# A change to a kernel

A Trainium2 kernel in raw Bass. Each change is traced through the code before it is run; then its result is given, and at the end why.

## The inputs

From the reference program:

~~~python
D_MODEL = 1024
BATCH = 1
SEQ = 256
DEPTH = 1
N_MEM = 256
EPS = 1e-6
MLSTM_HEADS = 4
MLSTM_HEAD_DIM = D_MODEL // MLSTM_HEADS
MLSTM_DIM = MLSTM_HEADS * MLSTM_HEAD_DIM
MLSTM_CHUNK = 128
CONV_WIDTH = 4
SGU_GROUPS = 8
SGU_GROUP_DIM = D_MODEL // SGU_GROUPS
SGU_DIM = SGU_GROUPS * SGU_GROUP_DIM
SGU_CHUNK = 128
N_BRANCH = 2
IN_WIDTHS = (2 * MLSTM_DIM, MLSTM_DIM, MLSTM_DIM, MLSTM_HEADS, MLSTM_HEADS, SGU_DIM, SGU_DIM, N_BRANCH * D_MODEL)
IN_DIM = sum(IN_WIDTHS)
SPLIT_POINTS = tuple(int(s) for s in np.cumsum(IN_WIDTHS)[:-1])
XATTN_HEADS = 4
XATTN_HEAD_DIM = D_MODEL // XATTN_HEADS
XATTN_DIM = XATTN_HEADS * XATTN_HEAD_DIM
MOE_GROUPS = 4
EXPERTS_PER_GROUP = 8
N_EXPERTS = MOE_GROUPS * EXPERTS_PER_GROUP
MOE_TOPK = 2
EXPERT_FF = D_MODEL // 2
MOE_BLOCK = 128
GRID_W = 64
CTX_LEN = 256
D_HYENA = 512
HYENA_ORDER = 2
FILTER_EMB = 33
FILTER_WIDTH = 64
FILTER_TARGET = 1e-2
FAST_DECAY_PCT = 0.3
SLOW_DECAY_PCT = 1.5
N_HEADS = 4
HEAD_DIM = 64
def setup_inputs(seed=0):
    out = dict(first_inputs(seed))
    for name, value in second_inputs(seed + 1).items():
        if name != "x":
            out[name + "_2"] = value
    return out
def setup_inputs(seed=0):
    import zlib
    import numpy as np
    out = dict(_drawn_inputs(seed))
    spreads = {}
    factors = {'norm_mix_g': 3.42,
     'b_gate': 8.0,
     'conv_b': 48.899,
     'mh_norm_g': 4.691,
     'sgu_norm_g': 5.064,
     'b_s': 4.104,
     'norm_x_g': 7.07,
     'norm_mem_g': 8.0,
     'b_rg': 64.0,
     'b_re': 37.744,
     'norm_f_g': 8.532,
     'b_ada_2': 3.325,
     'g_mix_post_2': 34.407,
     'g_ffn_pre_2': 2.725,
     'g_ffn_post_2': 36.074,
     'hy_conv_b_2': 28.69,
     'hy_f_b1_2': 18.183,
     'hy_f_b2_2': 19.125,
     'hy_f_b3_2': 4.639,
     'hy_f_freq_2': 25.343,
     'lambda_q1_2': 3.177,
     'lambda_k1_2': 170.824,
     'att_subln_g_2': 39.624,
     'norm_moe_g': 8.0,
     'w_rg': 3.051,
     'w_re': 3.004,
     'w1': 2.82,
     'g_mix_pre_2': 2.772,
     'hy_f_w1_2': 3.161,
     'hy_f_w2_2': 2.89,
     'hy_f_w3_2': 3.025,
     'lambda_q2_2': 8.0,
     'lambda_k2_2': 64.0}
    for name, (base, spread) in spreads.items():
        noise = np.random.default_rng([zlib.crc32(name.encode()), seed]).standard_normal(out[name].shape)
        drawn = base * np.exp(spread * noise) if base else spread * noise
        out[name] = __import__('jax').numpy.asarray(drawn.astype(out[name].dtype))
    for name, factor in factors.items():
        out[name] = (out[name] * factor).astype(out[name].dtype)
    return out
~~~

## The kernel

This version passes the check below. Parts that the changes do not touch are left out, as marked.

~~~python
from collections import deque
from contextlib import ExitStack
import concourse.bass as bass
from concourse import mybir
ALU = mybir.AluOpType
ACT = mybir.ActivationFunctionType
AX_X = mybir.AxisListType.X
F32 = mybir.dt.float32
F32R = mybir.dt.float32r
I32 = mybir.dt.int32
P = 128
D = 1024
KD = D // P
N = 256
NT = N // P
# ... lines 16 to 81 left out
    before = len(units)
# ... lines 83 to 102 left out
def two_blocks(nc, w, out):
# ... lines 104 to 119 left out
    with ExitStack() as ctx:
        def sb(name, shape, dt=F32):
            return ctx.enter_context(nc.sbuf_tensor(name, shape, dt))
        def sem(name):
            return ctx.enter_context(nc.semaphore(name))
# ... lines 125 to 130 left out
        arena, arena_parts = both("arena", [P, 16384])
        actT, actT_parts = both("actT", [P, KD, N])
        rows = sb("rows", [P, 4, D])
        ident = sb("ident", [P, P])
        ones = sb("ones", [P, P])
        before = sb("before", [P, P])
# ... lines 137 to 153 left out
        pick = sb("pick", [P, 2])
        gsc = sb("gsc", [P, 3, KD])
        rope = sb("rope", [P, 2, NT, 64])
        count_i = sb("count_i", [1, 1], I32)
        lam = sb("lam", [P, 4, 64])
        subg = sb("subg", [P, DV])
        fcol = sb("fcol", [64, 4])
        PS = [ctx.enter_context(nc.psum_tensor(f"bank{b}", [P, 512], F32)) for b in range(8)]
        def at(o, n):
            return arena[:, o:o + n]
        def tiles(o, t, n):
            return arena[:, o:o + t * n].rearrange("p (t n) -> p t n", t=t)
        qkT = tiles(0, 16, N)
        hq = arena[:, 0:2048].rearrange("p (h t n) -> p h t n", h=H, t=NT)
        wsT = tiles(2048, SG, P)
        V = tiles(4096, NT, D)
        OG = tiles(6144, NT, D)
        U = tiles(8192, NT, D)
        SV = tiles(10240, NT, D)
        G = tiles(12288, NT, 2 * D)
        COMB = tiles(12288, NT, D)
        hat0 = tiles(12288, NT, D)
        E = work[:, 0:384]
        PR = work[:, 384:768]
        memhat = tiles(4096, NT, D)
        kT2 = tiles(0, KD, N)
        V2 = tiles(2048, NT, D)
        hat2 = tiles(14336, NT, D)
        qT2 = tiles(4096, KD, N)
        pXs = [tiles(8192, NT, N), work[:, 0:512].rearrange("p (t n) -> p t n", t=NT)]
        pXT = tiles(8704, NT, N)
        hat3 = tiles(0, NT, D)
        rt = arena[:, 2048:4096]
        selB = arena[:, 3584:3840].rearrange("p (t c) -> p t c", t=NT)
        gateB = arena[:, 3840:4096].rearrange("p (t c) -> p t c", t=NT)
        selT = arena_parts[:, 4608:4864]
        xgT = arena[:, 5120:6144].rearrange("p (k b c) -> p k b c", b=2, k=KD)
        h13 = arena[:, 6144:7168].rearrange("p (b f) -> p b f", b=2)
        silT = arena[:, 7168:7680].rearrange("p (b k c) -> p b k c", b=2, k=KF)
# ... lines 193 to 198 stand in the diff
        hatH = tiles(0, NT, D)
        hF = tiles(12288, NT, 4 * DHY)
        spectra = hF.rearrange("p f (o i c) -> p f o i c", o=2, i=2)
        decay = tiles(9216, NT, DHY)
        fw3 = arena[0:65, 10240:12288]
        Kall = tiles(4096, 4, DHY)
        Vall = tiles(6144, 4, DHY)
        Q = tiles(8192, NT, DHY)
        qT4 = tiles(8192, H, N)
        kT4 = tiles(4096, H, 512)
        uT = tiles(0, 12, N)
        UT = tiles(9216, NT, 3 * DHY)
        Yre = tiles(0, NT, DHY)
        Yim = tiles(1024, NT, DHY)
        Ytmp = tiles(2048, NT, DHY)
        Z = tiles(3072, NT, DHY)
        G2 = tiles(12288, NT, 2 * D)
        P12 = actT[:].rearrange("p k n -> p (k n)").rearrange("p (b i n) -> p b i n", b=2, i=2)
        aT = arena[:, 9216:10240].rearrange("p (b j n) -> p b j n", b=2, j=4)
        O = tiles(2048, NT, DHY)
        Oc = tiles(3072, NT, DHY)
        comb2 = tiles(5120, NT, D)
        hat1 = tiles(5120, NT, D)
        mixed = tiles(0, NT, D)
        ffT = tiles(4096, FC, N)
        ffs = tiles(9728, 2, 512)
        def high_place(p):
            return ring_parts[:, p // 4, 1024 * (p % 4):1024 * (p % 4 + 1)]
        def split_tiles(high, low, k=KD):
            return [arena_parts[:, o:o + k * N].rearrange("p (k n) -> p k n", k=k) for o in (high, low)]
        mix_parts = split_tiles(14336, 12288)
        gate_parts = [split_tiles(2048, 4096)[0], actT_parts]
        mem_parts = [split_tiles(4096, 8192)[0], actT_parts]
        comb_parts = split_tiles(10240, 6144)
        x_parts = [split_tiles(6144, 8192)[0], actT_parts]
        o_parts = x_parts
        ctx_parts = [actT_parts, split_tiles(0, 10240)[1]]
        hT_place = AT[SLOT["hT"]]
        hT_parts = [ring_parts[:, hT_place, o:o + KD * N].rearrange("p (k n) -> p k n", k=KD) for o in (0, KD * N)]
# ... lines 238 to 242 left out
        ff_parts = split_tiles(2048, 12288)
        def ff_high(f):
            if f < 8:
                return arena_parts[:, f * N:(f + 1) * N]
            if f < 14:
                return arena_parts[:, 10752 + (f - 8) * N:10752 + (f - 7) * N]
            return arena_parts[:, 14336 + (f - 14) * N:14336 + (f - 13) * N]
        def ff_low(f):
            return arena_parts[:, 4096 + f * N:4096 + (f + 1) * N]
        ended = tiles(2048, NT, D)
        EARLY = 2
        hidden_tok = tiles(4096, 2 * EARLY, 256)
        featT = work[0:33, 0:N]
        fw1 = work[0:33, 256:320]
        fw2 = work[0:64, 320:384]
        hid1 = work[0:64, 384:640]
        hid65 = work[0:65, 384:640]
        hidt = arena[0:64, 13312:13568]
        def ada_parts(j):
            base = 3072 if j < 4 else 12288 if j < 7 else 9216
            return at(base + 512 * (j % 2), 512)
        bank_full = [sem(f"bank_full{b}") for b in range(8)]
        POOL_LOWS = range(4, 24)
        part_read = sem("part_read")
        high_ready, low_ready = sem("high_ready"), sem("low_ready")
        act_high, act_low = sem("act_high"), sem("act_low")
        hidden_high, hidden_low = sem("hidden_high"), sem("hidden_low")
        early_high, early_low = sem("early_high"), sem("early_low")
        bank_free = [sem(f"bank_free{b}") for b in range(8)]
        unit_loaded = [sem(f"unit_loaded{r}") for r in range(R + 1)]
        first_piece = [sem(f"first_piece{q}") for q in range(4)]
        act_chain, dve_chain, pool_chain = sem("act_chain"), sem("dve_chain"), sem("pool_chain")
        s = {}
        for name in ("E_ready G_ready O_rms On_ready SVn_ready Y_ready Z_ready a_ready choice_ready "
                     "comb2_ready comb_ready consts count_ready gmoe_in ctx_in decay_cols dexp dmax down filt_arg "
                     "filt_in squared hid_ones fw3_in filt_sin gate_rows hF_ready h_rms if_ready lam_dot lam_exp lam_in mem_in "
                     "misc_in norm_hat norm_rms out_stored p_ready qk_ready order_ready pick_ready G2_ready O_ms O_clamped rope_done rope_in "
                     "route_exp route_in rows1_in rows2_in rows_g rowsh_in rowsp_in sheet1_in sheet2_in silu_c "
                     "gut_silu dft_in pool_low upped wroute_in x0_in x1_in x_new xexp xmax ").split():
# ... lines 282 to 288 stand in the diff
        moe = moe_sems("moe")
        block = ctx.enter_context(nc.Block())
        ORDER = (0, 1, 3, 4, 2, 5)
        def moe_slot(u):
            n = ORDER.index(u)
            return R if n == R - 1 else (N_BEFORE + FREED[min(n, R - 1)]) % R
        def reach(eng, which, value):
            if not (isinstance(value, int) and value == 0):
                eng.wait_ge(which, value)
        def pass_program(eng, settle, step, alone, **loop):
            step(0, 0, False, True)
            with nc.Fori(1, PAIRS - 1, engines=[eng.engine], **loop) as i:
                step(i, 2 * i, True, True)
            eng.wait_ge(s["count_ready"], 1)
            most = eng.value_load(count_i[0:1, 0:1], min_val=0, max_val=N)
            step(PAIRS - 1, NE - 2, True, False)
            with eng.If(most > C):
                settle(1)
                with eng.Fori(1, PASSES) as p:
                    with eng.Fori(0, PAIRS) as i:
                        alone(p * PAIRS + i, p * NE + 2 * i)
                settle(PASSES)
        def chained(eng, chain):
            count = {}
            def did(ins, on=None, hold=True):
                which, value = on if isinstance(on, tuple) else (chain if on is None else on, None)
                ins.then_inc(which, 1)
                if value is None:
                    value = count[id(which)] = count.get(id(which), 0) + 1
                if hold:
                    eng.wait_ge(which, value)
            return did
        JOB = {}
        SPLIT = []
        PART_END = []
        UNIT_END = {}
        def full(eng, name):
            b, n = JOB[name]
            eng.wait_ge(bank_full[b], n + 1)
            return PS[b]
# ... lines 329 to 337 left out
        def _(pe):
# ... lines 339 to 341 left out
            def take(name, bank=None):
# ... lines 343 to 350 left out
                return PS[b]
# ... lines 352 to 408 left out
            def split_quarter(name, q, acts, jobs, kn=KD, banks=None):
# ... lines 410 to 414 left out
                for job, places in jobs:
                    mm = three_terms(PS[JOB[job][0]], places, q, acts, wts, kn)
# ... lines 417 to 436 left out
            def turn_block(name, src, t, g):
                ps = take(name)
                for j in range(4):
                    mm = pe.transpose(ps[:, j * P:(j + 1) * P], src[:, t, (4 * g + j) * P:(4 * g + j + 1) * P], ident[:])
# ... lines 441 to 447 left out
            def stay_busy(n):
                for _ in range(n):
                    pe.transpose(PS[7][:, 0:P], ident[:], ident[:])
# ... lines 451 to 455 left out
            give("sheet1", pe.transpose(ps[:, 0:S1_ROWS], sheet[0:S1_ROWS, :], ident[0:S1_ROWS, 0:S1_ROWS]))
# ... lines 457 to 480 left out
            for j in range(4):
# ... lines 482 to 490 left out
                if j == 2:
                    emptied(pe, "iftok")
                    ps = take("if")
                    for g in range(2):
                        for t in range(NT):
                            mm = pe.transpose(ps[0:H, g * N + t * P:g * N + (t + 1) * P],
                                              stat[:, 8 + t * 2 * H + g * H:8 + t * 2 * H + (g + 1) * H], ident[:])
# ... lines 498 to 502 left out
            give("sheet2", pe.transpose(ps[:, 0:S2_ROWS], sheet[0:S2_ROWS, :], ident[0:S2_ROWS, 0:S2_ROWS]))
            pe.wait_ge(s["gate_rows"], 3)
            ps = take("ifcols")
            for i, src in enumerate((rows[0:H, 3, 0:N], rows[0:H, 3, N:2 * N])):
                for t in range(NT):
                    mm = pe.transpose(ps[:, (2 * i + t) * H:(2 * i + t + 1) * H], src[:, t * P:(t + 1) * P], ident[0:H, 0:H])
            give("ifcols", mm)
            def scores(h):
                ps = take(f"mrow{h}")
                give(f"mrow{h}", pe.matmul(ps[:, 0:N], ident[0:H, h:h + 1].broadcast_to([H, P]), rows[0:H, 3, 2 * N:3 * N],
# ... lines 513 to 521 left out
            def weighted(h):
# ... lines 523 to 525 left out
                for t in range(NT):
                    ps = take(f"num{h}{t}")
                    for c0, c1, rhs in ((0, DH, None), (DH, DH + 1, ones[:, 0:1])):
# ... lines 529 to 555 left out
            for i in range(2):
                ps = take(f"ws{i}")
                for j in range(4):
                    mm = pe.transpose(ps[:, j * P:(j + 1) * P], ws[:, 4 * i + j, :], ident[:])
# ... lines 560 to 588 left out
            def split_tile(name, acts, t):
                take(f"{name}_{t}")
                for q in range(4):
                    if t == 0:
                        quarter_ready(name, q)
                    mm = three_terms(PS[JOB[f"{name}_{t}"][0]], [(0, 512, t, 0)], q, acts, weights(name, q, KD), KD)
# ... lines 595 to 632 left out
            def weights_turned(h):
                pe.wait_ge(s["p_ready"], 2 * (h + 1))
                ps = take(f"xpT{h}")
                for m in range(NT):
                    for t in range(NT):
                        mm = pe.transpose(ps[:, m * N + t * P:m * N + (t + 1) * P], pXs[h % 2][:, t, m * P:(m + 1) * P], ident[:])
# ... lines 639 to 676 left out
                ps = take(f"spec{o}{part}{f}", bank)
                for t in range(NT):
                    mm = pe.matmul(ps[:], tab[:, t, f * P:(f + 1) * P], hF[:, t, (2 * o + part) * 512:(2 * o + part + 1) * 512],
                                   start=(t == 0), stop=(t == 1))
                give(f"spec{o}{part}{f}", mm)
            def tile_logits(t):
                emptied(pe, f"moeT{2 * t}", f"moeT{2 * t + 1}")
                ps = PS[JOB["logits"][0]]
                for k in range(KD):
                    mm = pe.matmul(ps[:, t * 36:t * 36 + 36], actT[:, k, t * P:(t + 1) * P], wroute[:, k, :],
                                   start=(k == 0), stop=(k == KD - 1))
                return mm
            moeT = [f"moeT{i}" for i in range(4)]
            turn(moeT, hat3, hats=8, tiles_of=(0,))
            spectrum(0)
            pe.wait_ge(s["wroute_in"], 64)
            take("logits")
            tile_logits(0)
            turn(moeT, hat3, hats=8, tiles_of=(1,))
            spectrum(1)
            give("logits", tile_logits(1))
            for n in (2, 3):
                spectrum(n)
            spectrum(4, 4)
            pe.wait_ge(s["choice_ready"], 1)
            chosen = rt[:, 512:576].rearrange("p (t e) -> p t e", t=NT)
            ps = take("rank")
            pe.matmul(ps[:, 0:NE], before[:], chosen[:, 0, :], start=True, stop=True)
            pe.matmul(ps[:, NE:2 * NE], ones[:], chosen[:, 0, :], start=True, stop=False)
            pe.matmul(ps[:, NE:2 * NE], before[:], chosen[:, 1, :], start=False, stop=True)
            pe.matmul(ps[:, 2 * NE:3 * NE], ones[:], chosen[:, 0, :], start=True, stop=False)
            mm = pe.matmul(ps[:, 2 * NE:3 * NE], ones[:], chosen[:, 1, :], start=False, stop=True)
            give("rank", mm)
            spectrum(5, 5)
            def banks_free(*banks):
                for b in banks:
                    pe.wait_ge(bank_free[b], uses[b])
            banks_free(*[b for b in range(4) if b != JOB["rank"][0]])
            def gather(n, half):
# ... lines 716 to 721 stand in the diff
                                       selB[:, t, :], start=(t == 0), stop=(t == NT - 1))
                mm.then_inc(moe["gathered"], 1)
            def slots_turned(n):
# ... lines 725 to 733 stand in the diff
                return ring[:, moe_slot(u), :]
            def up(n, j):
                w1u = loaded(n, 3 * j).rearrange("p (k f) -> p k f", k=KD)
                w3u = loaded(n, 3 * j + 1).rearrange("p (k f) -> p k f", k=KD)
                reach(pe, moe["xg"], 2 * n + 2)
                reach(pe, moe["h13"], 2 * n + j)
                for k in range(KD):
                    pe.matmul(PS[2][0:C, :], xgT[:, k, j, :], w1u[:, k, :], start=(k == 0), stop=(k == KD - 1))
                    mm = pe.matmul(PS[2][C:2 * C, :], xgT[:, k, j, :], w3u[:, k, :], start=(k == 0), stop=(k == KD - 1))
                mm.then_inc(moe["upped"], 1)
            def turned(n, j):
                reach(pe, moe["h13"], 2 * n + j + 1)
                reach(pe, moe["hid"], 2 * n + j)
                for k in range(KF):
                    mm = pe.transpose(PS[3][:, k * P:(k + 1) * P], h13[:, j, k * P:(k + 1) * P], ident[:])
                mm.then_inc(moe["turned"], 1)
            def down(n):
                w2u = [loaded(n, 3 * j + 2).rearrange("p (k n) -> p k n", k=KF) for j in range(2)]
                reach(pe, moe["hid"], 2 * n + 2)
                for half in range(2):
                    reach(pe, moe[f"low{half}"], n)
                    for k in range(KF):
                        for j in range(2):
                            mm = pe.matmul(PS[4 + half][j * C:(j + 1) * C, :], hidT[:, j, k, :],
                                           w2u[j][:, k, half * 512:(half + 1) * 512], start=(k == 0), stop=(k == KF - 1),
# ... lines 759 to 765 stand in the diff
                    reach(pe, moe["acc"], 4 * n + max(2 * half + t - 1, 0))
                    for part in range(2):
                        mm = pe.matmul(PS[6 + t][:, :], selT[:, t * P:(t + 1) * P], yB[part][:, half * 512:(half + 1) * 512],
                                       start=(part == 0), stop=(part == 1))
                    mm.then_inc(moe["scattered"], 1)
            def step(n, col, after, before):
                up(n, 0)
                if after:
                    scatter(n - 1, 0)
                else:
                    spectrum(7, 7)
                slots_turned(n)
                turned(n, 0)
                if after:
                    scatter(n - 1, 1)
                up(n, 1)
                if before:
                    gather(n + 1, 0)
                turned(n, 1)
                if before:
                    gather(n + 1, 1)
                down(n)
                if not after:
                    banks_free(6, 7)
                if not before:
                    scatter(n, 0)
                    scatter(n, 1)
            def alone(n, col):
                gather(n, 0)
                gather(n, 1)
                up(n, 0)
                slots_turned(n)
                turned(n, 0)
                up(n, 1)
                turned(n, 1)
                down(n)
                scatter(n, 0)
                scatter(n, 1)
            def settle(passes):
                pe.wait_ge(moe["gt"], PAIRS * passes)
# ... lines 806 to 815 left out
            for q in range(2):
                quarter_high("p4x", q)
                for job, places in p4c:
                    three_terms(PS[JOB[job][0]], places, q, ctx_parts, weights("p4x", q, KD), KD, HIGH_WEIGHTS)
            for q in range(2):
                quarter_low("p4x", q)
                for job, places in p4c:
                    mm = three_terms(PS[JOB[job][0]], places, q, ctx_parts, weights("p4x", q, KD), KD, LOW_WEIGHTS)
# ... lines 824 to 838 left out
            for t in range(NT):
                for i in range(3):
                    ps = take(f"utok{t}{i}")
                    for j in range(4):
                        mm = pe.transpose(ps[:, j * P:(j + 1) * P], uT[:, 4 * i + j, t * P:(t + 1) * P], ident[:])
# ... lines 844 to 887 left out
            for t in range(NT):
                ps = bank(f"zT{t}")
                for j in range(4):
                    mm = pe.transpose(ps[:, j * P:(j + 1) * P], Z[:, t, j * P:(j + 1) * P], ident[:])
                give(f"zT{t}", mm)
            pe.wait_ge(s["rope_done"], 4)
            for t in range(NT):
                ps = bank(f"qT{t}")
                for h in range(H):
                    mm = pe.transpose(ps[:, h * P:(h + 1) * P], Q[:, t, h * P:(h + 1) * P], ident[:])
                give(f"qT{t}", mm)
            filler("p6", 2)
            for t in range(4):
                ps = bank(f"kT{t}")
                for h in range(H):
                    mm = pe.transpose(ps[:, h * P:(h + 1) * P], Kall[:, t, h * P:(h + 1) * P], ident[:])
# ... lines 904 to 912 left out
            def turned_weights(n):
                pe.wait_ge(s["a_ready"], n + 1)
                ps = take(f"aT{n}", 4)
                for j in range(4):
                    mm = pe.transpose(ps[:, j * P:(j + 1) * P], P12[:, n % 2, 0, j * P:(j + 1) * P], ident[:])
# ... lines 918 to 944 left out
            def heads_turned(q):
                if q == 3:
                    pe.wait_ge(s["On_ready"], 8)
                    for t in range(NT):
                        ps = take(f"oT{t}")
                        for j in range(4):
                            mm = pe.transpose(ps[:, j * P:(j + 1) * P], O[:, t, j * P:(j + 1) * P], ident[:])
# ... lines 952 to 959 left out
            for q in range(4):
                quarter_ready("attup", q)
                for job, places in wide[0:2]:
                    mm = three_terms(PS[JOB[job][0]], places, q, oT_parts, weights("attup", q, 4), 4)
                    if q == 3:
                        give(job, mm)
            for job, places in wide[2:4]:
                take(job)
                for q in range(4):
                    mm = three_terms(PS[JOB[job][0]], places, q, oT_parts, weights("attup", q, 4), 4)
# ... lines 970 to 978 left out
            def mixed_out(t, j, q, terms):
                return three_terms(PS[JOB[f"mo{j}_{t}"][0]], [(0, 512, t, 0)], q, comb2T_parts, weights(f"mo{j}", q, KD), KD, terms)
# ... lines 981 to 1010 left out
            def first_units(t, q, j, terms):
                return three_terms(PS[JOB[f"gut{j}_{t}"][0]], [(0, 512, t, 0)], q, ff_parts, weights(f"gu{j}", q, KD), KD, terms)
# ... lines 1013 to 1034 left out
            def hidden_turned(j):
                emptied(pe, f"gut{j}_0", f"gut{j}_1")
                ps = take(f"guT{j}")
                for c in range(2):
                    for t in range(NT):
                        mm = pe.transpose(ps[:, c * N + t * P:c * N + (t + 1) * P], hidden_tok[:, 2 * j + t, c * P:(c + 1) * P], ident[:])
                give(f"guT{j}", mm)
            for j in range(EARLY, FC // 2):
                if EARLY < j <= 2 * EARLY:
                    hidden_turned(j - EARLY - 1)
                split_product(f"gu{j}", ff_parts, [(f"{nm}{j}", [(c * N, N, None, 256 * i + c * P) for c in range(2)])
                                                   for i, nm in enumerate(("gate", "up"))])
# ... lines 1047 to 1077 left out
        def _(dve):
# ... lines 1079 to 1132 left out
            did(dve.tensor_reduce(pick[:], ident[:].rearrange("p (g r) -> p r g", g=4)[:, 0:2, :], AX_X, ALU.add), s["pick_ready"])
# ... lines 1134 to 1137 left out
            did(dve.tensor_copy(cols1[:], PS[JOB["sheet1"][0]][:, 0:S1_ROWS]), free("sheet1"))
# ... lines 1139 to 1174 left out
            did(dve.tensor_tensor_scan(t1, ones[0:H, 0:1].broadcast_to([H, N]), t2, 0.0, ALU.mult, ALU.add))
# ... lines 1176 to 1183 left out
            did(dve.tensor_copy(cols2[:], PS[JOB["sheet2"][0]][:, 0:S2_ROWS]), free("sheet2"))
# ... lines 1185 to 1460 left out
                dve.wait_ge(s["route_exp"], 2)
                did(dve.tensor_reduce(sg, eg, AX_X, ALU.add))
                did(dve.tensor_scalar(gate1, dv, 1.0, None, ALU.add))
                did(dve.tensor_tensor(gate1, gate1, sg, ALU.mult))
                did(dve.reciprocal(gate1, gate1))
                did(dve.tensor_tensor(gate2, gate1, dv, ALU.mult))
                for t in range(NT):
                    did(dve.tensor_scalar(GATE[:, t, 0:NE], oh1[:, t, :], gate1[:, t:t + 1], None, ALU.mult))
                    did(dve.scalar_tensor_tensor(out=GATE[:, t, 0:NE], in0=oh2[:, t, :], scalar=gate2[:, t:t + 1], in1=GATE[:, t, 0:NE],
                                                 op0=ALU.mult, op1=ALU.add))
            def rank_of_pass(p):
                did(dve.tensor_scalar(RK[:, :, p * NE:(p + 1) * NE], eq, -1.0 - p * C, None, ALU.add), hold=(p == 0))
            def other_passes():
                for p in range(1, PASSES):
                    did(dve.tensor_copy(GATE[:, :, p * NE:(p + 1) * NE], GATE[:, :, 0:NE]), hold=False)
                    rank_of_pass(p)
            ps = full(dve, "rank")
            did(dve.scalar_tensor_tensor(out=eq, in0=ps[:, 0:64].rearrange("p (t e) -> p t e", t=NT), scalar=1.0, in1=CH,
                                         op0=ALU.add, op1=ALU.mult))
            rank_of_pass(0)
            def select(n, e):
                slots_of(n, e)
                gates_of(n, e)
            def slots_of(n, e):
                reach(dve, moe["gathered"], 2 * n)
                reach(dve, moe["gated"], n)
                for j in range(2):
                    for t in range(NT):
                        ins = dve.tensor_scalar(selB[:, t, j * C:(j + 1) * C], slots[:], RK[:, t, bass.ds(e + j, 1)], None, ALU.is_equal)
                ins.then_inc(moe["sel"], 1)
            def gates_of(n, e):
                for j in range(2):
                    for t in range(NT):
                        ins = dve.tensor_scalar(gateB[:, t, j * C:(j + 1) * C], slots[:], RK[:, t, bass.ds(e + j, 1)],
                                                GATE[:, t, bass.ds(e + j, 1)], ALU.is_equal, ALU.mult)
                ins.then_inc(moe["gate"], 1)
            def xg(n, half):
                reach(dve, moe["gathered"], 2 * n + half + 1)
                reach(dve, moe["upped"], 2 * n)
# ... lines 1500 to 1505 stand in the diff
                dve.tensor_tensor(hidT[:, j], silT[:, j], PS[3][:].rearrange("p (k a c) -> p k a c", k=KF, a=2)[:, :, 1, :],
                                  ALU.mult).then_inc(moe["hid"], 1)
            def low(n, half):
                reach(dve, moe[f"y{half}"], n + 1)
                reach(dve, moe["scattered"], 4 * n)
                c = slice(half * 512, (half + 1) * 512)
                dve.scalar_tensor_tensor(out=yB[1][:, c], in0=PS[4 + half][:], scalar=slot_gate, in1=yB[0][:, c],
                                         op0=ALU.mult, op1=ALU.subtract).then_inc(moe[f"low{half}"], 1)
            def acc(n):
                for half in range(2):
                    for t in range(NT):
                        reach(dve, moe["scattered"], 4 * n + 2 * half + t + 1)
                        reach(dve, moe["acc"], 4 * n)
                        xs = x[:, t, half * 512:(half + 1) * 512]
                        dve.tensor_tensor(xs, xs, PS[6 + t][:], ALU.add).then_inc(moe["acc"], 1)
# ... lines 1521 to 1526 stand in the diff
                    xg(n + 1, 0)
                hid(n, 1)
                if before:
                    xg(n + 1, 1)
                if not after:
                    split_activations(ctx_parts, hcT)
                low(n, 0)
                low(n, 1)
                if not before:
                    acc(n)
            def alone(n, col):
# ... lines 1538 to 1543 stand in the diff
                low(n, 1)
                acc(n)
            def settle(passes):
                dve.wait_ge(moe["gt"], PAIRS * passes)
                dve.wait_ge(moe["acc"], 4 * PAIRS * passes)
            slots_of(0, 0)
            did(dve.tensor_reduce(cnt, ps[:, 64:96], AX_X, ALU.max), free("rank"))
            xg(0, 0)
            xg(0, 1)
            routing_gates()
            gates_of(0, 0)
            did(dve.tensor_copy(count_i[:], cnt[0:1, :]), s["count_ready"])
            other_passes()
            pass_program(dve, settle, step, alone)
            split_low(3)
            for t in range(NT):
                inv = inverse_rms()
                did(dve.scalar_tensor_tensor(out=x[:, t, :], in0=x[:, t, :], scalar=inv, in1=rows[:, 0, :],
                                             op0=ALU.mult, op1=ALU.mult), s["x_new"])
                split_low(1 - t)
            hat(hatH, x)
            split_low(2)
            turned_modulated([f"hT{i}" for i in range(4)], hT_plain, 0, 0, 0, (0,))
            split_low(1)
            turned_modulated([f"hT{i}" for i in range(4)], hT_plain, 0, 0, 0, (2,))
            split_low(1)
            split_activations(hT_parts, hT_plain, (0, 2, 1, 3))
            split_low(4)
            def rotate(v, tiles_of=range(NT)):
                for t in tiles_of:
                    a = v[:, t, :].rearrange("p (c d) -> p c d", d=64)
                    b = work[:, 0:512].rearrange("p (c d) -> p c d", d=64)
                    a4 = v[:, t, :].rearrange("p (c r h d) -> p (c r) h d", r=2, h=2, d=16)
                    b4 = work[:, 0:512].rearrange("p (c r h d) -> p (c r) h d", r=2, h=2, d=16)
                    for hf in range(2):
                        for r in range(2):
                            sn = rope[:, 1, t, r * 32 + hf * 16:r * 32 + hf * 16 + 16].unsqueeze(1).broadcast_to([P, 8, 16])
                            did(dve.tensor_tensor(b4[:, r::2, hf, :], a4[:, r::2, 1 - hf, :], sn, ALU.mult), hold=(hf == 1 and r == 1))
                    did(dve.tensor_tensor(a, a, rope[:, 0, t, :].unsqueeze(1).broadcast_to([P, 8, 64]), ALU.mult))
# ... lines 1583 to 1745 left out
            def first_hidden(j, t):
                name = f"gut{j}_{t}"
                dve.wait_ge(s["gut_silu"], NT * j + t + 1)
                did(dve.tensor_tensor(hidden_tok[:, 2 * j + t, :], ffs[:, t, 256 * j:256 * (j + 1)], PS[JOB[name][0]][:, 256:512], ALU.mult),
# ... lines 1750 to 1768 left out
            for j in range(EARLY, FC // 2):
                split_low()
                emptied(dve, f"gate{j}")
# ... lines 1772 to 1784 left out
        def _(act):
            did = chained(act, act_chain)
            norms, highs = [0], [0]
            def split_high(count=4):
                for _ in range(count):
                    n = highs[0]
                    highs[0] += 1
                    if n < len(SPLIT):
# ... lines 1793 to 1803 left out
                        act.activation(high, src, ACT.Copy).then_inc(high_ready, 1)
            def split_activations(names, parts, plain=actT, which=range(4)):
                for i in which:
                    emptied(act, names[i])
                    act.activation(eighth(i, parts[0]), eighth(i, plain), ACT.Copy).then_inc(act_high, 1)
            def split_banks(names, parts, places, k=4):
                for name, place in zip(names, places):
                    ps = full(act, name)
                    act.activation(parts[0][place], ps[:].rearrange("p (k n) -> p k n", k=k), ACT.Copy).then_inc(act_high, 1)
            def rms(src, dst, tiles_of=range(NT)):
                for t in tiles_of:
                    n = norms[0]
                    norms[0] += 1
                    did(act.activation(dst[:, t, :], src[:, t, :], ACT.Square, accum_out=msq[:, n, 0:1]))
                    did(act.activation(msq[:, n, 0:1], msq[:, n, 0:1], ACT.Sqrt, scale=1.0 / src.shape[2], bias=eps[:, 0:1]), s["norm_rms"])
            def rms_of_banks(tag, t, junk):
# ... lines 1820 to 1822 left out
                for half in range(2):
                    ps = full(act, f"{tag}{half}_{t}")
                    did(act.activation(junk[:, t, half * 512:(half + 1) * 512], ps[:], ACT.Square, accum_out=sums[:, half:half + 1]),
# ... lines 1826 to 1863 left out
            did(act.activation(stat[:, 8:24], ps[:, 0:16], ACT.Copy), free("iftok"))
# ... lines 1865 to 1870 left out
            did(act.activation(lrow, lrow, ACT.Ln, bias=ones[0:H, 0:1]), s["decay_cols"])
# ... lines 1872 to 1877 left out
            for j in range(2):
                if j:
                    split_high()
                for t in range(NT):
                    nm = f"v{j}_{t}"
                    ps = full(act, nm)
                    did(act.activation(V[:, t, j * 512:(j + 1) * 512], ps[:], ACT.Copy), free(nm))
# ... lines 1885 to 1890 left out
            def gated(j, kind, dst, func):
# ... lines 1892 to 1897 left out
            gated(0, "o", OG, ACT.Sigmoid)
            decay_weights(1)
            split_high()
            gated(1, "o", OG, ACT.Sigmoid)
            decay_weights(2)
            split_high()
            gated(0, "u", U, ACT.Gelu_apprx_tanh)
            decay_weights(3)
            split_high()
            gated(1, "u", U, ACT.Gelu_apprx_tanh)
# ... lines 1908 to 1910 left out
            gated(0, "sv", SV, ACT.Gelu_apprx_tanh)
            split_high()
            gated(1, "sv", SV, ACT.Gelu_apprx_tanh)
            split_high(2)
            emptied(act, *[f"num{h}{t}" for h in range(H) for t in range(NT)])
            for h in range(H):
                for t in range(NT):
                    did(act.activation(G[:, 0, 0:DH], hq[:, h, t, :], ACT.Square, accum_out=stat[:, 32 + h * NT + t:33 + h * NT + t]))
# ... lines 1919 to 1932 left out
            def ada(j):
# ... lines 1934 to 1936 left out
                did(act.activation(ada_parts(j), ps[:], ACT.Copy), free(f"adaA{j}"), hold=False)
# ... lines 1938 to 1946 left out
            def values(j, tiles_of=range(NT)):
                for t in tiles_of:
                    nm = f"xv{j}_{t}"
                    ps = full(act, nm)
                    did(act.activation(V2[:, t, j * 512:(j + 1) * 512], ps[:], ACT.Copy), free(nm))
# ... lines 1952 to 1978 left out
            for i in range(4):
                nm = f"xq{i // 2}_{i % 2}"
                ps = full(act, nm)
                did(act.activation(qT2[:, 2 * i:2 * i + 2, :], ps[:].rearrange("p (k n) -> p k n", k=2), ACT.Copy), free(nm))
            emptied(act, *jobs_of("f3_", 2, 4, ""))
            def exponentials(h):
# ... lines 1985 to 1987 left out
                ps = PS[JOB[f"xs{h}"][0]]
                o = 8 + 8 * (h % 2)
                for t in range(NT):
                    did(act.activation(pXs[h % 2][:, t, :], ps[:, t * N:(t + 1) * N], ACT.Exp, scale=DH ** -0.5, bias=stat[:, o + 2 + t:o + 3 + t],
                                       accum_out=stat[:, o + 4 + t:o + 5 + t]), s["xexp"])
                act.sem_inc(free(f"xs{h}")[0], 1)
            ada(7)
            exponentials(0)
            exponentials(1)
            ada(8)
            for h in range(H):
                split_high(1)
                split_banks([f"xo{h}"], o_parts, [(slice(None), slice(2 * h, 2 * h + 2), slice(None))], 2)
                if h + 2 < H:
                    exponentials(h + 2)
                if h + 1 < H:
                    ada(9 + h)
            split_high(3)
            act.wait_ge(s["ctx_in"], 16)
            rms(ctxt, tiles(4096, NT, D), (0,))
            split_high(1)
            rms(ctxt, tiles(4096, NT, D), (1,))
            for t in range(NT):
                emptied(act, f"xout0_{t}", f"xout1_{t}")
                rms(x, hat3, (t,))
            def spectrum(o, part):
                full(act, f"spec{o}{part}1")
                for f in range(2):
                    nm = f"spec{o}{part}{f}"
                    ps = full(act, nm)
                    did(act.activation(spectra[:, f, o, part, :], ps[:], ACT.Copy), free(nm), hold=False)
            spectrum(0, 0)
            eg = rt[:, 112:120]
            dv = rt[:, 392:394]
            act.wait_ge(s["route_in"], 1)
            did(act.activation(eg, eg, ACT.Exp), s["route_exp"])
            spectrum(0, 1)
            act.wait_ge(s["route_in"], 2)
            did(act.activation(dv, dv, ACT.Exp), s["route_exp"])
# ... lines 2027 to 2036 stand in the diff
                act.activation(h13[:, j, :].rearrange("p (k q) -> p k q", k=KF),
                               PS[2][:].rearrange("p (q k) -> p k q", k=KF), ACT.Copy).then_inc(moe["h13"], 1)
            def sil(n, j):
                reach(act, moe["turned"], 2 * n + j + 1)
                reach(act, moe["hid"], 2 * n + j)
                act.activation(silT[:, j], PS[3][:].rearrange("p (k a c) -> p k a c", k=KF, a=2)[:, :, 0, :], ACT.Silu)\
                   .then_inc(moe["sil"], 1)
            def high(n, half):
                reach(act, moe["down"], 2 * n + half + 1)
                reach(act, moe["gt"], n + 1)
                reach(act, moe["scattered"], 4 * n)
                act.activation(yB[0][:, half * 512:(half + 1) * 512], PS[4 + half][:], ACT.Copy, scale=slot_gate)\
                   .then_inc(moe[f"y{half}"], 1)
            def step(n, col, after, before):
                h(n, 0)
                if not after and before:
                    spectrum(1, 1)
                sil(n, 0)
                gt(n)
                h(n, 1)
                sil(n, 1)
                if not after and before:
                    full(act, "logits")
                    split_activations([f"ctxT{i}" for i in range(4)], ctx_parts, hcT)
                high(n, 0)
                high(n, 1)
            def alone(n, col):
                step(n, col, False, False)
            def settle(passes):
                act.wait_ge(moe["gt"], PAIRS * passes)
                if passes > 1:
                    act.wait_ge(moe["acc"], 4 * PAIRS * passes)
            pass_program(act, settle, step, alone)
            split_high(3)
            act.wait_ge(moe["acc"], 4 * PAIRS)
            rms(x, tiles(2048, NT, D), (0,))
            split_high(1)
            rms(x, tiles(2048, NT, D), (1,))
# ... lines 2075 to 2087 left out
            def evicted(tag, dst, first=0):
                for t in range(NT):
                    name = f"{tag}_{t}"
                    ps = full(act, name)
                    did(act.activation(dst[:, first + t, :], ps[:], ACT.Copy), free(name), hold=False)
# ... lines 2093 to 2097 left out
            for t in range(NT):
                for i in (1, 2):
                    ps = full(act, f"utok{t}{i}")
                    did(act.activation(UT[:, t, i * 512:(i + 1) * 512], ps[:], ACT.Copy), free(f"utok{t}{i}"), hold=False)
# ... lines 2102 to 2109 left out
            for t in range(NT):
                ps = full(act, f"qT{t}")
                did(act.activation(qT4[:, :, t * P:(t + 1) * P], ps[:].rearrange("p (h n) -> p h n", h=H), ACT.Copy), free(f"qT{t}"), hold=False)
            split_high(2)
            full(act, "kT3")
            for t in range(4):
                ps = full(act, f"kT{t}")
                did(act.activation(kT4[:, :, t * P:(t + 1) * P], ps[:].rearrange("p (h n) -> p h n", h=H), ACT.Copy), free(f"kT{t}"), hold=False)
            def gate_columns(j):
                act.wait_ge(s["Y_ready"], 8)
                for t in range(NT):
                    nm = f"gg{j}_{t}"
                    ps = full(act, nm)
                    did(act.activation(G2[:, t, j * 512:(j + 1) * 512], ps[:], ACT.Copy), free(nm), hold=False)
            gate_columns(0)
            def exponentials(n):
# ... lines 2126 to 2129 left out
                for i in range(2):
                    nm = f"ds{n}{i}"
                    ps = full(act, nm)
                    did(act.activation(P12[:, n % 2, i, :], ps[:], ACT.Exp, scale=0.125, bias=stat[:, o + 2 + i:o + 3 + i],
                                       accum_out=stat[:, o + 4 + i:o + 5 + i]), s["dexp"])
                    act.sem_inc(free(nm)[0], 1)
            exponentials(0)
            for n in range(H * NT):
# ... lines 2138 to 2145 left out
                did(act.activation(aT[:, n % 2], ps[:].rearrange("p (k n) -> p k n", k=4), ACT.Copy), free(f"aT{n}"), hold=False)
            split_high(3)
            act.wait_ge(s["O_clamped"], 1)
            for n in range(H * NT):
                h, t = divmod(n, NT)
                o = Oc[:, t, h * DV:(h + 1) * DV]
                did(act.activation(o, o, ACT.Square, scale=OSCALE, accum_out=stat[:, 32 + n:33 + n]), s["O_rms"] if n == 7 else None)
# ... lines 2153 to 2203 left out
            def hidden_highs(j):
                emptied(act, f"up{j}")
                for f in (2 * j, 2 * j + 1):
                    act.activation(ff_high(f), ffT[:, f, :], ACT.Copy).then_inc(hidden_high, 1)
            def early_highs(j):
                ps = full(act, f"guT{j}")
                for c in range(2):
                    act.activation(ff_high(2 * j + c), ps[:, c * N:(c + 1) * N], ACT.Copy).then_inc(early_high, 1)
            for j in range(EARLY, FC // 2):
                split_high()
                ps = full(act, f"gate{j}")
# ... lines 2215 to 2218 left out
                did(act.activation(ffs[:, j % 2, :], ps[:], ACT.Silu), free(f"gate{j}"))
# ... lines 2220 to 2229 left out
        def _(pool):
            did = chained(pool, pool_chain)
            pool.memset(eps[:], EPS).then_inc(s["consts"], 1)
            pool.memset(ones[:], 1.0).then_inc(s["consts"], 1)
            did(pool.memset(ident[:], 0.0))
# ... lines 2235 to 2237 left out
            pool.affine_select(out=ident[:], in_=ident[:], compare_op=ALU.not_equal, fill=1.0, base=0, pattern=[[-1, P]],
# ... lines 2239 to 2316 left out
        def _(sp):
# ... lines 2318 to 2339 left out
            def computed(n):
                def wait(u):
                    if u % 3 == 2:
                        sp.wait_ge(moe["down"], 2 * n + 2)
                    else:
                        sp.wait_ge(moe["upped"], 2 * n + u // 3 + 1)
# ... lines 2346 to 2357 left out
            with sp.If(most > C):
# ... lines 2359 to 2361 left out
                sp.wait_ge(moe["upped"], NE * PASSES)
                sp.wait_ge(moe["down"], NE * PASSES)
# ... lines 2364 to 2415 left out
~~~

## The check

Each version is built for the chip and then run in the instruction-level simulator with its race detector on. The run must end, and the outputs must be finite and agree with the reference within bounds. A version can fail by a data race, a semaphore race, a deadlock, NaN or inf, wrong values, a read of memory that it has not written, or a refusal by the build. The simulator fills memory that was never written with NaN and refuses most reads of bytes that still belong to an earlier tile.

## Change 1, to the kernel above

~~~diff
--- before.py
+++ after.py
@@ -193,6 +193,7 @@
         hidT = arena[:, 7680:8192].rearrange("p (b k c) -> p b k c", b=2, k=KF)
         yB = [arena_parts[:, 8192:9216], arena_parts[:, 9216:10240]]
         slot_gate = stat[:, 0:1]
+        gate_rest = arena[:, 4864:5120]
         dft_tabs = [tiles(9216 + 512 * i, 2, N) for i in range(2)]
         ctxt = tiles(10240, NT, D)
         hcT = tiles(10240, KD, N)
@@ -282,7 +283,7 @@
             s[name] = sem(name)
         def moe_sems(tag):
             m = {n: sem(f"{tag}_{n}") for n in (
-                "sel", "gate", "gathered", "gated", "upped", "turned", "down", "scattered",
+                "sel", "gate", "gathered", "gated", "picked", "upped", "turned", "down", "scattered",
                 "xg", "gt", "h13", "sil", "hid", "y0", "y1", "low0", "low1", "acc")}
             m["loaded"] = [sem(f"{tag}_loaded{r}") for r in range(R + 1)]
             return m
@@ -716,6 +717,7 @@
                 reach(pe, moe["sel"], n + 1)
                 reach(pe, moe["xg"], 2 * n)
                 reach(pe, moe["gt"], n)
+                reach(pe, moe["picked"], n)
                 for k in range(KD // 2):
                     for t in range(NT):
                         mm = pe.matmul(PS[half][:, k * P:(k + 1) * P], hat3[:, t, (4 * half + k) * P:(4 * half + k + 1) * P],
@@ -725,9 +727,7 @@
                 reach(pe, moe["gate"], n + 1)
                 reach(pe, moe["xg"], 2 * n + 2)
                 for t in range(NT):
-                    pe.transpose(PS[1][:, t * P:(t + 1) * P], selB[:, t, :], ident[:])
-                for t in range(NT):
-                    mm = pe.matmul(PS[1][:, N:N + 1], gateB[:, t, :], ones[:, 0:1], start=(t == 0), stop=(t == NT - 1))
+                    mm = pe.transpose(PS[1][:, t * P:(t + 1) * P], gateB[:, t, :], ident[:])
                 mm.then_inc(moe["gated"], 1)
             def loaded(n, u):
                 pe.wait_ge(moe["loaded"][u], 16 * (n + 1))
@@ -759,7 +759,7 @@
                                            skip_group_check=True)
                     mm.then_inc(moe["down"], 1)
             def scatter(n, half):
-                reach(pe, moe["gt"], n + 1)
+                reach(pe, moe["picked"], n + 1)
                 reach(pe, moe[f"y{half}"], n + 1)
                 reach(pe, moe[f"low{half}"], n + 1)
                 for t in range(NT):
@@ -1500,6 +1500,10 @@
                 g8 = gmoe[:, 4 * half:4 * half + 4].unsqueeze(2).broadcast_to([P, KD // 2, P])
                 dve.tensor_tensor(xgT[:, 4 * half:4 * half + 4].rearrange("p k b c -> p k (b c)"),
                                   PS[half][:].rearrange("p (k c) -> p k c", k=KD // 2), g8, ALU.mult).then_inc(moe["xg"], 1)
+            def picked(n):
+                reach(dve, moe["gated"], n + 1)
+                reach(dve, moe["scattered"], 4 * n)
+                dve.tensor_scalar(selT, PS[1][:, 0:N], 0.0, None, ALU.not_equal).then_inc(moe["picked"], 1)
             def hid(n, j):
                 reach(dve, moe["sil"], 2 * n + j + 1)
                 reach(dve, moe["down"], 2 * n)
@@ -1521,6 +1525,7 @@
             def step(n, col, after, before):
                 if after:
                     acc(n - 1)
+                picked(n)
                 hid(n, 0)
                 if before:
                     select(n + 1, col + 2)
@@ -1538,6 +1543,7 @@
                 select(n, col)
                 xg(n, 0)
                 xg(n, 1)
+                picked(n)
                 hid(n, 0)
                 hid(n, 1)
                 low(n, 0)
@@ -2027,10 +2033,8 @@
             spectrum(1, 0)
             def gt(n):
                 reach(act, moe["gated"], n + 1)
-                reach(act, moe["scattered"], 4 * n)
                 reach(act, moe["low1"], n)
-                act.activation(slot_gate, PS[1][:, N:N + 1], ACT.Copy)
-                act.activation(selT, PS[1][:, 0:N], ACT.Copy).then_inc(moe["gt"], 1)
+                act.activation(gate_rest, PS[1][:, 0:N], ACT.Copy, accum_out=slot_gate).then_inc(moe["gt"], 1)
             def h(n, j):
                 reach(act, moe["upped"], 2 * n + j + 1)
                 reach(act, moe["turned"], 2 * n)
~~~

### Trace

1. The diff, hunk by hunk.
- Hunk 1 adds `gate_rest = arena[:, 4864:5120]`, 256 fp32 columns.
- Hunk 2 adds the semaphore `moe["picked"]`.
- Hunk 3 makes `gather` on PE wait `picked >= n` before writing PS[0] or PS[1].
- Hunk 4 makes `slots_turned` transpose `gateB` instead of `selB` into `PS[1][:, 0:256]`, and drops the matmul into column N.
- Hunk 5 makes `scatter` wait `picked >= n+1` in place of `gt >= n+1`.
- Hunk 6 adds `picked(n)` on DVE: reads `PS[1][:, 0:N]`, writes `selT`, increments `picked`.
- Hunks 7 and 8 call it before `hid(n, 0)` in `step` and `alone`.
- Hunk 9 turns `gt(n)` on ACT into one Copy of `PS[1][:, 0:N]` to `gate_rest` with `accum_out=slot_gate`, and drops the `scattered >= 4n` wait and the `selT` write.

2. Does `gate_rest` overlap a live buffer? `selT` is columns 4608 to 4863 and `xgT` starts at 5120, so 4864 to 5119 lies exactly between them. The earlier names on those columns (`V`, `memhat`, `qT2`, the first of `mem_parts`) precede the expert phase, and ACT's own `rms(ctxt, tiles(4096, NT, D))` wrote them as junk under held waits before the routing. `Kall` and `kT4` come after the loop. No new allocation is made, and nothing reads `gate_rest`.

3. Does `gate_rest` race with itself? `gt(n+1)` waits `low1 >= n+1`; `low(n, 1)` waits `y1 >= n+1`; `high(n, 1)` increments `y1` after waiting `gt >= n+1`. The write of trip n is therefore complete before that of trip n+1. The same chain puts the DVE and ACT reads of `slot_gate` in trip n ahead of its next write.

4. Is the data in PS[1] ready and legal? `slots_turned` waits `gate >= n+1`, incremented by the last instruction of `gates_of`, and `xg >= 2n+2`, so both `xg` reads of the gathered banks are done. `gateB[:, t, :]` is [128, 128] fp32, the same shape as `selB[:, t, :]`. `gated` rides on the last transpose, and the Trainium skill, TensorE: Matmul & The Clock Gate, states that matmuls complete in program order, which covers t = 0. The next write of `gateB` comes behind `slots_of`, which waits `gated >= n`.

5. Values. After the transpose, partition s holds the gate of the token in slot s at that token's column and 0 elsewhere. The row sum has at most one non-zero term and equals the old column N. `not_equal` to 0.0 gives the old one-hot row unless a gate is exactly 0. `gate2 = gate1 * dv` can underflow to 0 with the scaled router weights; then `slot_gate` is 0, `yB` is 0 in that slot, and the scatter adds nothing in either form. The arithmetic agrees.

6. Operands. DVE takes one PSUM input and writes SBUF, which is allowed. `selT` is a view of `arena_parts`, whose dtype is set in lines left out, as is any builder rule on a DVE compare writing it or on Copy with `accum_out`. Neither is guessed at.

7. Who reads PS[1] after `gated`? Two engines now do:
- ACT: `reach(act, moe["gated"], n + 1)`, `reach(act, moe["low1"], n)`, then the Copy of `PS[1][:, 0:N]`.
- DVE: `reach(dve, moe["gated"], n + 1)`, `reach(dve, moe["scattered"], 4 * n)`, then `tensor_scalar` on `PS[1][:, 0:N]`.
Before the change ACT alone read this bank at this point. Both reads cover all 128 partitions of bank 1. The question is whether any chain orders one before the other.

8. Trip 0, DVE side. Before `picked(0)` DVE has run `slots_of(0, 0)`, `xg(0, 0)`, `xg(0, 1)`, `routing_gates()` (waits `route_exp >= 2`), `gates_of`, `other_passes`. `picked(0)` waits `gated >= 1`; `4 * 0` emits no wait. `gated` comes from PE, whose waits up to `slots_turned(0)` include `sel`, `xg`, `gate`, weights and bank semaphores; `gt >= 0` is skipped. Nothing names `gt >= 1`, so `gt(0)` is not ordered before `picked(0)`.

9. Trip 0, ACT side. The order is `h(0, 0)`, `spectrum(1, 1)`, `sil(0, 0)`, `gt(0)`. `sil(0, 0)` waits `turned >= 1` and `hid >= 0` (skipped). PE's `turned(0, 0)` waits `h13 >= 1`, an ACT increment, and follows `slots_turned(0)`. `gt(0)` waits `gated >= 1`, and `low1 >= 0` is skipped. The spectrum waits are on PE's `bank_full`. No wait depends on `picked >= 1` or on a DVE instruction behind `picked(0)`: the first such is `hid(0, 0)`, which ACT waits on only in `sil(0, 1)`, after `gt(0)`. The two reads are unordered.

10. Trip 7. `picked(7)` follows `acc(6)` and waits `gated >= 8`, `scattered >= 28`. PE issues `scatter(6, 1)` after `turned(7, 0)`, behind `picked >= 7`, `y1 >= 7`, `low1 >= 7`, all from trip 6. `gt(7)` waits `gated >= 8`, `low1 >= 7`, behind `sil(7, 0)` with `hid >= 14`, also trip 6. No link exists between `gt(7)` and `picked(7)`; the last trip and `alone` have the same form.

11. Does a read against a read matter? The Trainium skill, PSUM — Partial Sum Buffer, states that any two different engines on one bank and quadrant at once raise `PSUM_COLLISION`, a ScalarE read with a VectorE read included, and that colliding readers get wrong data. This is raw Bass, so no framework adds a wait. The passing code keeps such readers apart: `sil` on ACT and `hid` on DVE share PS[3] only through `sil >= 2n+j+1`, and `high` and `low` share PS[4+half] only through `y{half}`. The new pair has no such semaphore, which makes it a bank conflict from trip 0 on.

12. Writers of PS[1]. `gather(n+1, 1)` waits `gt >= n+1` and `picked >= n+1`, so both readers finish before the overwrite. `selT` is rewritten by `picked(n+1)` after `scattered >= 4n+4` and read by `scatter(n)` after `picked >= n+1`, so both directions hold. The dropped `gt` wait in `scatter` is still implied by `y{half}`.

13. Is there a cycle? `picked(1)` needs `gated >= 2` and `scattered >= 4`. `scatter(0, 1)` needs `picked >= 1`, `y1 >= 1`, `low1 >= 1` and `acc >= 1`, then `acc >= 2`; `acc(0)` precedes `picked(1)` on DVE. `turned(1, 0)` needs `hid >= 2` from trip 0. `hid(1, 0)` is needed first by `turned(1, 1)`, issued after `scatter(0, 1)`. In `alone`, `picked(n)` needs `slots_turned(n)`, which needs `select`, `xg` and the loaded weights, and `h13`, `gt` and `picked` of earlier position. Every wait can be met, and `picked` rises once per trip from a single producer.

14. Weighing. Values, counts and write ordering close in steps 2 to 5, 12 and 13. The one fault in the printed lines is the unordered ACT read in `gt(n)` and DVE read in `picked(n)` of bank 1, missing its order on every trip and first met at n = 0. A build refusal over the operands of step 6 would come earlier but has no printed support. A pass needs the detector to tolerate two readers in one bank. The forecast is a PSUM bank conflict, reported as a data race.

Verdict before the run: it fails with a data race (chance of passing: 14 in 100).

### Result

The version failed with a data race.

~~~text
PsumBankConflict: PSUM bank conflict (core 0): Activation READ(bank1) and the earlier DVE READ(bank1) both use PSUM bank 1, partitions 0-31, and nothing orders them: the earlier instruction is DVE instruction #484 and engine Activation is only synchronized with DVE instructions through #476.
Prior Instruction I-7071 : DVE TensorScalarPtr wait:S[moe_gated]>=1 out=[dt.float32r@arena_parts_set+4608:[[16384, 128], [1, 256]]] in=[dt.float32@bank1_set:[[512, 128], [1, 256]], 0] op0=AluOpType.not_equal reverse0=False op1=AluOpType.bypass reverse1=False apply_transpose=False is_tensor_scalar_addr=False is_scalar_tensor_tensor=False is_tensor_tensor_scan=False negate_second_output=False  update:S[moe_picked]++1
Current Instruction I-8957 : ACT Activation wait:S[moe_gated]>=1 out=[dt.float32@arena_set+4864:[[16384, 128], [1, 256]], dt.float32@stat_set:[[64, 128], [1, 1]]] in=[dt.float32@bank1_set:[[512, 128], [1, 256]], 0, 1, 0] func=ActivationFunctionType.Copy  update:S[moe_gt]++1
~~~

## Trying a fix

Steps 7 to 9 and 11 found this fault: I-7071 is `picked(0)` on DVE (#484), I-8957 is `gt(0)` on Activation, ordered only through DVE #476. This repair orders both bank 1 reads; `picked` waits on `gt`, which already follows `sil(n, 0)` needed by `hid(n, 0)`.

~~~diff
--- before.py
+++ after.py
@@ -1502,4 +1502,5 @@
                                   PS[half][:].rearrange("p (k c) -> p k c", k=KD // 2), g8, ALU.mult).then_inc(moe["xg"], 1)
             def picked(n):
+                reach(dve, moe["gt"], n + 1)
                 reach(dve, moe["gated"], n + 1)
                 reach(dve, moe["scattered"], 4 * n)
~~~

`gt(n)` increments `gt` on completion of its bank 1 read, so `picked(n)` starts afterwards, in `step` and `alone` alike. `gt(n)` needs only `gated`, `low1 >= n` and earlier ACT work, none behind `picked(n)`, so no cycle arises. The count is one per trip from one producer. What remains is a fault hidden so far, in the new `gate_rest` or `selT` writes against left-out lines, or in values. A pass is likely. Chance of passing: 86 in 100.

The patched version passed the check.

By the code, the one wait orders the two bank 1 reads on every trip and in `alone`, and the run reported no conflict. Nothing printed shows whether the run entered `alone`, which runs only where `most > C`. The patched version was not run on a chip. The patch cures the fault and keeps every part of the change. It gives up the freedom of `picked(n)` to run before `gt(n)`, and makes the `gated` wait in `picked` redundant. A wait on `picked >= n + 1` in `gt` would by the code order the pair the other way; it was not run.

## Why change 1 failed

The rule is in the message and in the Trainium skill, PSUM — Partial Sum Buffer, which agree: two engines may not use one bank and quadrant at once, read against read included. By that page, an overlap on a chip raises `PSUM_COLLISION` and the readers mostly get wrong data; a chip was not run. In the kernel before the change, ACT alone read the bank between `gated` and the next `gather` into it.

The trace in hindsight. Steps 7 to 9 and 11 decided the case, and they hold. The doubt of step 6 is settled: the build accepted the DVE compare writing float32r into `arena_parts` and the Copy with `accum_out`. Step 2 rested partly on left-out lines for the earlier users of columns 4864 to 5119. The value argument of step 5 is supported by the patched version, which keeps `not_equal` and the accumulated sum. The trace named no second fault, and the run showed none.

To carry over. In raw Bass, when a PSUM read is moved or added on a second engine, check that a semaphore orders it against every other engine's access to that bank and quadrant, reads included. A wait of both readers on the same producer semaphore does not by itself order one against the other.
